# A change to a kernel

A Trainium2 kernel in Tile for eight cores. Each change is traced through the code before it is run; then its result is given, and at the end why.

## The inputs

From the reference program:

~~~python
D_MODEL = 1024
BATCH = 1
SEQ = 512
DEPTH = 2
GRID_W = 64
CTX_LEN = 256
N_MIXERS = 2
N_HEADS = 16
HEAD_DIM = D_MODEL // N_HEADS
D_FF = 2816
CONV_WIDTH = 31
WIN_R = 8
WIN_C = 16
N_MOD = 9
N_CONV_LAYERS = (DEPTH + 1) // 2
N_NA_LAYERS = DEPTH // 2
RMS_EPS = 1e-6
LN_EPS = 1e-5
MASK_VALUE = -1e30
kernel_name = 'hybrid_conformer_natten_dit_trunk'
_drawn_inputs = setup_float32
def setup_float32(seed: int = 0) -> dict:
    key = jax.random.key(0)
    ks = iter(jax.random.split(key, 32))
    def nrm(shape, scale):
        return jax.random.normal(next(ks), shape, jnp.float32) * scale
    D, F = D_MODEL, D_FF
    return {
        'x': nrm((BATCH, SEQ, D), 1.0),
        'c': nrm((BATCH, D), 1.0),
        'ctx': nrm((BATCH, CTX_LEN, D), 1.0),
        'c_ctx': nrm((D,), 1.0),
        'mod_w': nrm((DEPTH, D, N_MOD * D), 0.5 * D ** -0.5),
        'mod_b': nrm((DEPTH, N_MOD * D), 0.02),
        'norm_g': 1.0 + nrm((DEPTH, 3, D), 0.05),
        'ffn_w_gate': nrm((DEPTH, 2, D, F), D ** -0.5),
        'ffn_w_up': nrm((DEPTH, 2, D, F), D ** -0.5),
        'ffn_w_down': nrm((DEPTH, 2, F, D), F ** -0.5),
        'conv_w_pw1': nrm((N_CONV_LAYERS, D, 2 * D), D ** -0.5),
        'conv_b_pw1': nrm((N_CONV_LAYERS, 2 * D), 0.02),
        'conv_w_dw': nrm((N_CONV_LAYERS, CONV_WIDTH, D), CONV_WIDTH ** -0.5),
        'conv_b_dw': nrm((N_CONV_LAYERS, D), 0.02),
        'conv_ln_g': 1.0 + nrm((N_CONV_LAYERS, D), 0.05),
        'conv_ln_b': nrm((N_CONV_LAYERS, D), 0.02),
        'conv_w_pw2': nrm((N_CONV_LAYERS, D, D), D ** -0.5),
        'conv_b_pw2': nrm((N_CONV_LAYERS, D), 0.02),
        'na_w_qkv': nrm((N_NA_LAYERS, D, 3 * D), D ** -0.5),
        'na_b_qkv': nrm((N_NA_LAYERS, 3 * D), 0.02),
        'na_rpb': nrm((N_NA_LAYERS, N_HEADS, 2 * WIN_R - 1, 2 * WIN_C - 1), 0.1),
        'na_w_o': nrm((N_NA_LAYERS, D, D), D ** -0.5),
        'na_b_o': nrm((N_NA_LAYERS, D), 0.02),
        'final_g': 1.0 + nrm((D,), 0.05),
    }
def setup_float32(seed=0):
    import zlib
    import numpy as np
    out = dict(_drawn_inputs(seed))
    spreads = {}
    factors = {'norm_g': 3.039,
     'conv_b_pw1': 8.0,
     'conv_b_dw': 7.992,
     'conv_ln_g': 5.219,
     'conv_ln_b': 8.0,
     'conv_b_pw2': 8.0,
     'na_b_qkv': 8.0,
     'na_rpb': 8.0,
     'na_b_o': 8.0}
    for name, (base, spread) in spreads.items():
        noise = np.random.default_rng([zlib.crc32(name.encode()), seed]).standard_normal(out[name].shape)
        drawn = base * np.exp(spread * noise) if base else spread * noise
        out[name] = jnp.asarray(drawn.astype(out[name].dtype))
    for name, factor in factors.items():
        out[name] = (out[name] * factor).astype(out[name].dtype)
    return out
def setup_inputs():
    return {k: jnp.asarray(v).astype(jnp.bfloat16) for k, v in setup_float32(0).items()}
~~~

## The kernel

This version passes the check below.

~~~python
from collections import deque
from contextlib import ExitStack
import numpy as np
import ml_dtypes
from concourse import mybir
import concourse.bass as bass
BF = mybir.dt.bfloat16
F32 = mybir.dt.float32
U16 = mybir.dt.uint16
ACT = mybir.ActivationFunctionType
OP = mybir.AluOpType
AX = mybir.AxisListType
GROUPS = [list(range(8))]
RMS_EPS = 1e-6
LN_EPS = 1e-5
MASK_VALUE = -1e30
D = 1024
NT = 256
MSG = 264
FT = ((0, 128), (128, 128), (256, 96))
TAPS = 31
def input_shard_spec():
    a = ("core_a", "core_b", "hbm")
    return {
        "x": (None, None, a), "ctx": (None, None, a),
        "norm_g": (None, None, a),
        "ffn_w_gate": (None, None, None, a), "ffn_w_up": (None, None, None, a),
        "ffn_w_down": (None, None, a, None),
        "conv_w_dw": (None, None, a), "conv_b_dw": (None, a), "conv_ln_g": (None, a),
        "conv_ln_b": (None, a), "conv_w_pw2": (None, None, a), "conv_b_pw2": (None, a),
        "na_rpb": (None, a, None, None), "na_w_o": (None, None, a), "na_b_o": (None, a),
        "final_g": (a,),
    }
def _mask():
    out = np.zeros((128, 3, 8, 32), np.float32)
    for v, n in enumerate((0, 1, 3)):
        start = min(max(n * 16 - 8, 0), 32)
        for c in range(16):
            q0 = min(max(n * 16 + c - 8, 0), 48)
            kc = start + np.arange(32)
            row = np.where((kc >= q0) & (kc < q0 + 16), 0.0, MASK_VALUE)
            for r in range(8):
                out[127 - (16 * r + c), v] = row[None, :]
    return out.astype(ml_dtypes.bfloat16)
def kernel(tc, ins, outs):
    nc = tc.nc
    out = outs[0]
    ident_np = np.eye(128, dtype=np.float32).astype(ml_dtypes.bfloat16)
    const_np = np.concatenate([ident_np, ident_np[::-1]], axis=1)
    const_d = nc.inline_tensor(const_np, name="const_ident")
    mask_d = nc.inline_tensor(_mask().reshape(128, 768), name="const_mask")
    E = mybir.EngineType
    with ExitStack() as st:
        cpool = st.enter_context(tc.sbuf_pool(name="cpool", bufs=1))
        wpool = st.enter_context(tc.sbuf_pool(name="wpool", bufs=2))
        mpool = st.enter_context(tc.sbuf_pool(name="mpool", bufs=3))
        tpool = st.enter_context(tc.sbuf_pool(name="tpool", bufs=3))
        xpool = st.enter_context(tc.sbuf_pool(name="xpool", bufs=2))
        ppool = st.enter_context(tc.psum_pool(name="ppool", bufs=4))
        dpool = st.enter_context(tc.psum_pool(name="dpool", bufs=2))
        spool = st.enter_context(tc.psum_pool(name="spool", bufs=2))
        st.enter_context(tc.manual_schedule(engines={E.PE, E.Pool, E.SP, E.DVE, E.Activation}))
        load = nc.sync.dma_start
        xtok = cpool.tile([128, 6, 128], BF, name="xtok")
        load(out=xtok[:, 4:6, :], in_=ins["ctx"][0].rearrange("(t p) c -> p t c", p=128))
        load(out=xtok[:, 0:4, :], in_=ins["x"][0].rearrange("(t p) c -> p t c", p=128))
        pid = nc.sync.partition_id()
        crow = cpool.tile([16, 128], BF, name="crow")
        vrow = cpool.tile([24, 128], BF, name="vrow")
        lrow = cpool.tile([42, 128], BF, name="lrow")
        const = cpool.tile([128, 256], BF, name="const")
        vload = nc.scalar.dma_start
        vload(out=crow[0:8, :], in_=ins["c"][0].rearrange("(k c) -> k c", c=128))
        vload(out=crow[8:16, :], in_=ins["c_ctx"].rearrange("(k c) -> k c", c=128))
        vload(out=const[:], in_=const_d[:, :])
        vload(out=vrow[18:24, :], in_=ins["norm_g"].rearrange("i j c -> (i j) c"))
        pida = nc.scalar.partition_id()
        vload(out=vrow[0:18, :], in_=ins["mod_b"].rearrange("i (n c) -> (i n) c", c=D)[:, bass.ds(pida * 128, 128)])
        ident, flip = const[:, 0:128], const[:, 128:256]
        mod_w = ins["mod_w"].rearrange("i (k p) (n c) -> i n p k c", p=128, c=D)
        modw, ffw = {}, {}
        mine = lambda ap: ap[:, :, bass.ds(pid * 128, 128)]
        def load_mod(i, n):
            modw[i, n] = mpool.tile([128, 8, 128], BF, name=f"modw_{i}_{n}", tag="modw", bufs=6)
            return load(out=modw[i, n][:], in_=mine(mod_w[i, n]))
        def load_ffn(i, j):
            def part(which, h):
                if (i, j) not in ffw:
                    ffw[i, j] = (wpool.tile([128, 8, 352], BF, name=f"wg{i}{j}", tag="wg"),
                                 wpool.tile([128, 8, 352], BF, name=f"wu{i}{j}", tag="wu"),
                                 wpool.tile([128, 3, D], BF, name=f"wd{i}{j}", tag="wd"))
                t = ffw[i, j][which]
                if which < 2:
                    v = ins["ffn_w_up" if which else "ffn_w_gate"][i, j].rearrange("(k p) f -> p k f", p=128)
                    return load(out=t[:, 4 * h:4 * h + 4, :], in_=v[:, 4 * h:4 * h + 4, :])
                v = ins["ffn_w_down"][i, j]
                if h == 0:
                    return load(out=t[:, 0:2, :], in_=v[0:256, :].rearrange("(k p) c -> p k c", p=128))
                return load(out=t[0:96, 2, :], in_=v[256:352, :])
            return [lambda w=w, h=h: part(w, h) for w in range(3) for h in range(2)]
        load_mod(0, 1)
        load_mod(0, 0)
        def load_late():
            load(out=lrow[0:2, :], in_=ins["conv_b_pw1"][0].rearrange("(s c) -> s c", c=D)[:, bass.ds(pid * 128, 128)])
            for row, nm in ((2, "conv_b_dw"), (3, "conv_ln_g"), (4, "conv_ln_b"), (5, "conv_b_pw2"), (9, "na_b_o")):
                load(out=lrow[row:row + 1, :], in_=ins[nm][:, :])
            load(out=lrow[6:9, :], in_=ins["na_b_qkv"][0].rearrange("(s c) -> s c", c=D)[:, bass.ds(pid * 128, 128)])
            load(out=lrow[10:11, :], in_=ins["final_g"].rearrange("(o c) -> o c", o=1))
            load(out=lrow[11:42, :], in_=ins["conv_w_dw"][0])
        wpw1 = cpool.tile([128, 8, 2, 128], BF, name="wpw1")
        wpw2 = cpool.tile([128, 8, 128], BF, name="wpw2")
        wqkv = cpool.tile([128, 8, 3, 128], BF, name="wqkv")
        wo = cpool.tile([128, 8, 128], BF, name="wo")
        rp = cpool.tile([2, 512], BF, name="rp")
        mask = cpool.tile([128, 3, 256], BF, name="mask")
        wide = cpool.tile([128, 2, 8, 48], BF, name="wide")
        rpd = nc.dram_tensor("rpd", [2, 512], BF)
        nc.vector.memset(rp[:], 0.0)
        def load_cols(dst, src, s):
            return load(out=dst[:, :, s, :], in_=mine(src.rearrange("(k p) (s c) -> s p k c", p=128, c=D)[s]))
        def load_wide(h):
            for r in range(8):
                d = load(out=wide[16 * r:16 * r + 16, h, :, :], in_=bass.AP(rpd, h * 512 + 31 * r, [[1, 16], [31, 8], [1, 48]]))
            return d
        rows = lambda ap: ap.rearrange("(k p) c -> p k c", p=128)
        first = load_ffn(0, 0)
        queue = deque(
            [lambda n=n: load_mod(0, n) for n in (2, 3, 4)]
            + [lambda s=s: load_cols(wpw1, ins["conv_w_pw1"][0], s) for s in range(2)]
            + [lambda: load_mod(0, 5), lambda: load(out=wpw2[:], in_=rows(ins["conv_w_pw2"][0]))]
            + load_ffn(0, 1)
            + [lambda n=n: load_mod(0, n) for n in (6, 7)]
            + [lambda: load(out=rp[:, 16:481], in_=ins["na_rpb"][0].rearrange("h a b -> h (a b)")),
               lambda: load(out=rpd[:, :], in_=rp[:]),
               lambda: load_mod(0, 8), lambda: load_mod(1, 0), lambda: load_mod(1, 1),
               lambda: load(out=mask[:], in_=mask_d[:, :].rearrange("p (v f) -> p v f", v=3)),
               lambda: load_wide(0), lambda: load_wide(1)]
            + load_ffn(1, 0)
            + [lambda: load_mod(1, 2)]
            + [lambda s=s: load_cols(wqkv, ins["na_w_qkv"][0], s) for s in range(3)]
            + [lambda: load_mod(1, 3), lambda: load_mod(1, 4)]
            + [lambda: load(out=wo[:], in_=rows(ins["na_w_o"][0]))]
            + [lambda: load_mod(1, 5)]
            + load_ffn(1, 1)
            + [lambda n=n: load_mod(1, n) for n in (6, 7, 8)])
        order = mybir.DependencyInfo(mybir.DependencyClass.Sync, mybir.DependencyReason.DATA)
        def pump(after, n=1):
            for _ in range(min(n, len(queue))):
                d = queue.popleft()()
                tc.add_manual_dep(d.ins, after.ins.name, order, reason="load pacing")
        for f in first[0:2]:
            f()
        ones = cpool.tile([128, 1], BF, name="ones")
        nc.vector.memset(ones[:], 1.0)
        mhalf = cpool.tile([128, 4], F32, name="mhalf")
        nc.vector.memset(mhalf[:], -0.5)
        vec = cpool.tile([128, 66], F32, name="vec")
        p = spool.tile([128, 512], BF, name="vps", tag="sm")
        nc.tensor.transpose(p[:, 0:16], crow[:], ident[0:16, 0:16])
        scf = cpool.tile([128, 16], F32, name="scf")
        sc = cpool.tile([128, 2, 16], BF, name="sc")
        nc.scalar.activation(scf[:], p[:, 0:16], ACT.Silu)
        nc.vector.tensor_copy(sc[:, 0, :], scf[:])
        nc.vector.tensor_tensor(sc[:, 1, :], scf[:], sc[:, 0, :], op=OP.subtract)
        scv = sc[:].rearrange("p s (v k) -> p k (s v)", v=2)
        vcol = lambda r: vec[:, r:r + 1]
        MB, NG = 0, 18
        BPW1, BDW, LNG, LNB, BPW2, BQKV, BO, FG, WDW = 24, 26, 27, 28, 29, 30, 33, 34, 35
        xr = cpool.tile([128, 768], F32, name="xr")
        def load_x(t0, n):
            p = spool.tile([128, 512], BF, name="xps", tag="sm")
            for t in range(n):
                nc.tensor.transpose(p[:, t * 128:(t + 1) * 128], xtok[:, t0 + t, :], ident)
            nc.vector.tensor_copy(xr[:, t0 * 128:(t0 + n) * 128], p[:, 0:n * 128])
        mod = cpool.tile([128, 2, 9, 2], F32, name="mod")
        gsc = cpool.tile([128, 2, 3, 2], F32, name="gsc")
        hgate = cpool.tile([128, 2, 3, 2], F32, name="hgate")
        def make_mod(i, n):
            ps = spool.tile([128, 512], F32, name="mps", tag="sm")
            for k in range(8):
                nc.tensor.matmul(ps[:, 0:4], modw[i, n][:, k, :], scv[:, k, :], start=(k == 0), stop=(k == 7))
            nc.vector.tensor_scalar(mod[:, i, n, :], ps[:, 0:2], vcol(MB + 9 * i + n), None, op0=OP.add)
            nc.vector.tensor_tensor(mod[:, i, n, :], mod[:, i, n, :], ps[:, 2:4], op=OP.add)
            j = n // 3
            if n % 3 == 1:
                nc.vector.tensor_scalar(gsc[:, i, j, :], mod[:, i, n, :], 1.0, vcol(NG + 3 * i + j), op0=OP.add, op1=OP.mult)
            if n % 3 == 2:
                nc.vector.tensor_scalar(hgate[:, i, j, :], mod[:, i, n, :], 0.5, None, op0=OP.mult)
        load_x(4, 2)
        load_x(0, 4)
        xl = xr[:, 0:512].rearrange("p (r c) -> p r c", c=64)
        VIEW = {"X1": xr[:, 0:256], "X2": xr[:, 256:512], "C": xr[:, 512:768],
                "L": xl[:, :, 0:32], "R": xl[:, :, 32:64]}
        LANE = {"X1": 0, "X2": 1, "C": 2, "L": 0, "R": 1}
        def like(ap, g):
            return ap.rearrange("p (r c) -> p r c", c=32) if g in "LR" else ap
        def exchange(g, dst, src, **pattern):
            with tc.collective(replica_groups=GROUPS, shared_outs=[dst], sems=1, stream=LANE[g]) as cc:
                inc = cc.remote_dma_broadcast_einops(dst, src, remote_sem=cc.sems[0], **pattern)
                cc.wait_inc(cc.sems[0], inc, acquire=[dst])
        def gather(g, dst, src):
            exchange(g, dst.bitcast(U16), src.bitcast(U16), repeat="R p f -> S p R f")
        def halves(vals, cols):
            hi = tpool.tile([128, 2 * cols], BF, name="hi")
            lo = tpool.tile([128, 2 * cols], BF, name="lo")
            nc.vector.tensor_copy(hi[:], vals[:])
            nc.vector.tensor_tensor(lo[:], vals[:], hi[:], op=OP.subtract)
            return hi, lo
        def spread(g, parts, cols, name):
            ps = spool.tile([128, 512], F32, name="bps", tag="sm")
            for t in range(2 * cols):
                for s, h in enumerate(parts):
                    nc.tensor.matmul(ps[:, t * 128:(t + 1) * 128], h[:, t:t + 1].to_broadcast([128, 128]), ident, start=(s == 0), stop=(s == 1))
            sb = xpool.tile([128, cols * NT], F32, name=name, tag=f"spread{cols}_{LANE[g]}", bufs=1)
            nc.scalar.copy(sb[:], ps[:, 0:cols * NT])
            return sb
        def power(name, in_):
            n = in_.shape[1]
            r = tpool.tile([128, n], F32, name=name)
            nc.gpsimd.tensor_tensor(r[:], in_, mhalf[:, 0:n], op=OP.pow)
            return r
        def squares(g):
            sq = tpool.tile([128, NT], BF, name="sq")
            nc.scalar.activation(like(sq[:], g), VIEW[g], ACT.Square)
            return sq
        def sums(sq, dst):
            ps = spool.tile([128, 512], F32, name="ssps", tag="sm")
            for t in range(2):
                nc.tensor.matmul(ps[:, t:t + 1], sq[:, t * 128:(t + 1) * 128], ones[:], start=True, stop=True)
            nc.vector.tensor_copy(dst, ps[:, 0:2])
        def rms_of(sums):
            ss = tpool.tile([128, 2], F32, name="ss")
            nc.vector.tensor_reduce(ss[:], sums.rearrange("p r t -> p t r"), axis=AX.X, op=OP.add)
            nc.vector.tensor_scalar(ss[:], ss[:], 1.0 / D, RMS_EPS, op0=OP.mult, op1=OP.add)
            return power("rstd", ss[:])
        msgs = {}
        def norm_squares(g, i, j):
            msg = xpool.tile([128, MSG], BF, name=f"msg_{g}{i}{j}", tag=f"msg{LANE[g]}")
            msgs[g] = (msg, squares(g), f"{g}{i}{j}")
        def norm_scale(g, i, j):
            v = 1 if g == "C" else 0
            msg = msgs[g][0]
            last = nc.vector.tensor_scalar(like(msg[:, 0:NT], g), VIEW[g], gsc[:, i, j, v:v + 1], None, op0=OP.mult)
            nc.vector.tensor_copy(msg[:, NT:NT + 1], mod[:, i, 3 * j, v:v + 1])
            nc.vector.memset(msg[:, NT + 1:NT + 2], 0.0)
            nc.vector.memset(msg[:, NT + 6:MSG], 0.0)
            return last
        def pre_norm(g, i, j):
            norm_squares(g, i, j)
            norm_scale(g, i, j)
        def norm_sums(g):
            msg, sq, name = msgs[g]
            sums(sq, msg[:, NT + 2:NT + 6].bitcast(F32))
        def norm_gather(g):
            msg, sq, name = msgs[g]
            ev[g] = xpool.tile([128, 8, MSG], BF, name=f"ev_{name}", tag=f"ev{LANE[g]}", bufs=1)
            gather(g, ev[g][:], msg[:])
        def post_norm(g):
            norm_sums(g)
            norm_gather(g)
        def recv_norm(g, ev):
            r = rms_of(ev[:, :, NT + 2:NT + 6].bitcast(F32))
            return halves(r, 1)
        class Ffn:
            def __init__(self, g, i, j):
                self.g, self.i, self.j = g, i, j
                self.P = {}
                self.hid = None
            def mm(self, n):
                m, w = divmod(n, 2)
                mo, mw = FT[m]
                e, wt = ev[self.g], ffw[self.i, self.j][w]
                P = ppool.tile([128, 512], F32, name="P", tag="big")
                for k in range(8):
                    last = nc.tensor.matmul(P[:mw, 0:NT + 1], wt[:, k, mo:mo + mw], e[:, k, 0:NT + 1], start=(k == 0), stop=(k == 7))
                pump(last)
                self.P[n] = P
            def post(self, n):
                m, w = divmod(n, 2)
                mw, P, g = FT[m][1], self.P[n], self.g
                if self.hid is None:
                    self.hid = xpool.tile([128, 3, NT], BF, name=f"hid_{g}{self.i}{self.j}", tag=f"hid{LANE[g]}", bufs=1)
                t = tpool.tile([128, NT], F32, name="t")
                nc.vector.tensor_tensor(t[:mw], P[:mw, 0:NT], rb[g][:mw], op=OP.mult)
                if w == 0:
                    b = tpool.tile([128, 1], F32, name="b")
                    nc.vector.tensor_copy(b[:mw], P[:mw, NT:NT + 1])
                    self.sg = tpool.tile([128, NT], F32, name="sg")
                    nc.scalar.activation(self.sg[:mw], t[:mw], ACT.Silu, bias=b[:mw])
                else:
                    nc.vector.scalar_tensor_tensor(self.hid[:mw, m, :], t[:mw], P[:mw, NT:NT + 1], self.sg[:mw], op0=OP.add, op1=OP.mult)
            def up(self, first=0, hooks={}):
                for n in range(first, 6):
                    self.mm(n)
                    self.post(n)
                    if n in hooks:
                        hooks[n]()
            def down(self, hook=lambda: None):
                ffn_down(self.g, self.i, self.j, self.hid, hook)
        def ffn_down(g, i, j, hid, hook=lambda: None):
            wd = ffw[i, j][2]
            snd = xpool.tile([128, 8, NT], BF, name=f"snd_{g}{i}{j}", tag=f"snd{LANE[g]}", bufs=1)
            pss = [dpool.tile([128, 2, NT], F32, name="dn", tag="dn") for q in range(2)]
            def mms(ps, q, s, ms):
                for m in ms:
                    mw = FT[m][1]
                    nc.tensor.matmul(ps[:, s, :], wd[:mw, m, (2 * q + s) * 128:(2 * q + s + 1) * 128], hid[:mw, m, :], start=(m == 0), stop=(m == 2))
            mms(pss[0], 0, 0, (0, 1))
            mms(pss[1], 1, 0, (0, 1))
            for q in range(4):
                if q < 2:
                    ps = pss[q]
                    mms(ps, q, 0, (2,))
                else:
                    ps = dpool.tile([128, 2, NT], F32, name="dn", tag="dn")
                    mms(ps, q, 0, (0, 1, 2))
                mms(ps, q, 1, (0, 1, 2))
                nc.scalar.copy(snd[:, 2 * q:2 * q + 2, :], ps[:])
                if q == 1:
                    hook()
            rcv[g] = xpool.tile([128, 8, NT], BF, name=f"rcv_{g}{i}{j}", tag=f"rcv{LANE[g]}", bufs=1)
            exchange(g, rcv[g][:], snd[:], rearrange="R p S f -> S p R f")
        ev, rb, rcv, part = {}, {}, {}, {}
        def ffn_add(g):
            a4 = tpool.tile([128, 4, NT], BF, name="a4", bufs=2)
            a2 = tpool.tile([128, 2, NT], F32, name="a2", bufs=2)
            nc.vector.tensor_tensor(a4[:], rcv[g][:, 0:4, :], rcv[g][:, 4:8, :], op=OP.add)
            nc.vector.tensor_tensor(a2[:], a4[:, 0:2, :], a4[:, 2:4, :], op=OP.add)
            part[g] = a2
        def ffn_end(g, i, j):
            v = 1 if g == "C" else 0
            a2 = part[g]
            a1 = tpool.tile([128, NT], F32, name="a1", bufs=2)
            nc.vector.tensor_tensor(a1[:], a2[:, 0, :], a2[:, 1, :], op=OP.add)
            nc.vector.scalar_tensor_tensor(VIEW[g], like(a1[:], g), hgate[:, i, 2 * j:2 * j + 1, v], VIEW[g], op0=OP.mult, op1=OP.add)
        def send(g, i, j):
            pre_norm(g, i, j)
            post_norm(g)
        def recv_a(g):
            part[g, "r"] = recv_norm(g, ev[g])
        def recv_b(g):
            rb[g] = spread(g, part[g, "r"], 1, f"rb_{g}")
        def recv(g):
            recv_a(g)
            recv_b(g)
        def after(i, j):
            return (i, 1) if j == 0 else (i + 1, 0)
        def stream(blocks, first, before, after_last, hooks={}):
            prev = before
            for b, cur in enumerate(blocks):
                nxt = blocks[b + 1] if b + 1 < len(blocks) else None
                hk = dict(hooks.get(b, {}))
                cur.up(first, hk)
                if nxt:
                    nxt.mm(0)
                    recv_a(nxt.g)
                if prev:
                    ffn_add(prev[0])
                    ffn_end(*prev)
                if nxt:
                    cur.down(lambda: recv_b(nxt.g))
                    if prev:
                        pre_norm(prev[0], *after(*prev[1:]))
                    nxt.post(0)
                    nxt.mm(1)
                    nxt.post(1)
                    if prev:
                        post_norm(prev[0])
                    prev, first = (cur.g, cur.i, cur.j), 2
                else:
                    after_last(cur)
        for g in ("C", "X1", "X2"):
            norm_squares(g, 0, 0)
            norm_sums(g)
        p = spool.tile([128, 512], BF, name="vps", tag="sm")
        nc.tensor.transpose(p[:, 0:24], vrow[:], ident[0:24, 0:24])
        nc.vector.tensor_copy(vec[:, 0:24], p[:, 0:24])
        make_mod(0, 1)
        make_mod(0, 0)
        last = norm_scale("C", 0, 0)
        norm_gather("C")
        for f in first[2:6]:
            d = f()
            tc.add_manual_dep(d.ins, last.ins.name, order, reason="load pacing")
        load_late()
        norm_scale("X1", 0, 0)
        norm_scale("X2", 0, 0)
        recv_a("C")
        def late_vectors():
            p = spool.tile([128, 512], BF, name="vps", tag="sm")
            nc.tensor.transpose(p[:, 0:42], lrow[:], ident[0:42, 0:42])
            nc.vector.tensor_copy(vec[:, 24:66], p[:, 0:42])
        diag = cpool.tile([128, TAPS, 128], BF, name="diag")
        def make_diag(a, b):
            for w in range(a, b):
                nc.vector.tensor_scalar(diag[:, w, :], ident, vcol(WDW + w), None, op0=OP.mult)
        mods = lambda i, *ns: [make_mod(i, n) for n in ns]
        c00 = Ffn("C", 0, 0)
        c00.mm(0)
        recv_b("C")
        c00.post(0)
        norm_gather("X1")
        c00.mm(1)
        c00.post(1)
        def last00(cur):
            recv_a("C")
            pw1_mm("C", 1)
            cur.down(lambda: recv_b("C"))
            pre_norm("X1", 0, 1)
        up = {"X": cpool.tile([128, 512 + 30], BF, name="upx"), "C": cpool.tile([128, 256 + 30], BF, name="upc")}
        for k, n in (("X", 512), ("C", 256)):
            nc.gpsimd.memset(up[k][:, 0:15], 0.0)
            nc.gpsimd.memset(up[k][:, 15 + n:30 + n], 0.0)
        UPOS = {"X1": ("X", 0), "X2": ("X", 256), "C": ("C", 0)}
        pw1p = {}
        def pw1_mm(g, s):
            P = ppool.tile([128, 512], F32, name="A", tag="big")
            for k in range(8):
                nc.tensor.matmul(P[:, 0:NT + 1], wpw1[:, k, s, :], ev[g][:, k, 0:NT + 1], start=(k == 0), stop=(k == 7))
            pw1p[g, s] = P
        def pw1_post(g):
            A, B = pw1p[g, 0], pw1p[g, 1]
            bt = tpool.tile([128, 2], F32, name="bt")
            tg = tpool.tile([128, NT], F32, name="tgf")
            th = tpool.tile([128, NT], BF, name="th")
            ta = tpool.tile([128, NT], F32, name="taf")
            a = tpool.tile([128, NT], BF, name="a")
            nc.vector.tensor_scalar(bt[:, 1:2], B[:, NT:NT + 1], vcol(BPW1 + 1), 0.5, op0=OP.add, op1=OP.mult)
            nc.vector.tensor_tensor(tg[:], B[:, 0:NT], rb[g][:], op=OP.mult)
            nc.scalar.activation(th[:], tg[:], ACT.Tanh, bias=bt[:, 1:2], scale=0.5)
            nc.vector.tensor_scalar(bt[:, 0:1], A[:, NT:NT + 1], vcol(BPW1), None, op0=OP.add)
            nc.vector.tensor_tensor(ta[:], A[:, 0:NT], rb[g][:], op=OP.mult)
            nc.vector.tensor_scalar(a[:], ta[:], bt[:, 0:1], 0.5, op0=OP.add, op1=OP.mult)
            k, o = UPOS[g]
            nc.vector.scalar_tensor_tensor(up[k][:, 15 + o:15 + o + NT], th[:], 1.0, a[:], op0=OP.add, op1=OP.mult)
        uc, sevs, evv = {}, {}, {}
        cps = {}
        def conv(g, a=0, b=TAPS, hooks={}):
            k, o = UPOS[g]
            if a == 0:
                cps[g] = dpool.tile([128, 2, NT], F32, name="dn", tag="dn")
            for w in range(a, b):
                last = nc.tensor.matmul(cps[g][:, 0, :], diag[:, w, :], up[k][:, o + w:o + w + NT], start=(w == 0), stop=(w == TAPS - 1))
                if w in hooks:
                    hooks[w]()
            pump(last)
        def conv_post(g):
            ps = cps[g]
            u = xpool.tile([128, NT], BF, name=f"uc_{g}", tag=f"uc{LANE[g]}", bufs=1)
            sq = tpool.tile([128, NT], BF, name="csq")
            nc.vector.tensor_scalar(u[:], ps[:, 0, :], vcol(BDW), None, op0=OP.add)
            nc.scalar.activation(sq[:], ps[:, 0, :], ACT.Square, bias=vcol(BDW))
            uc[g] = (u, sq)
        def conv_sums(g):
            sp = spool.tile([128, 512], F32, name="ssps", tag="sm")
            for s, src in enumerate(uc[g]):
                for t in range(2):
                    nc.tensor.matmul(sp[:, 2 * s + t:2 * s + t + 1], src[:, t * 128:(t + 1) * 128], ones[:], start=True, stop=True)
            smsg = xpool.tile([128, 8], BF, name=f"smsg_{g}", tag=f"smsg{LANE[g]}", bufs=1)
            nc.vector.tensor_copy(smsg[:].bitcast(F32), sp[:, 0:4])
            sev = xpool.tile([128, 8, 8], BF, name=f"sev_{g}", tag=f"sev{LANE[g]}", bufs=1)
            gather(g, sev[:], smsg[:])
            sevs[g] = sev
        def ln_a(g):
            sev = sevs[g]
            s4 = tpool.tile([128, 4], F32, name="s4")
            nc.vector.tensor_reduce(s4[:], sev[:].bitcast(F32).rearrange("p r t -> p t r"), axis=AX.X, op=OP.add)
            mv = tpool.tile([128, 4], F32, name="mv")
            nc.vector.tensor_scalar(mv[:], s4[:], 1.0 / D, None, op0=OP.mult)
            m2 = tpool.tile([128, 2], F32, name="m2")
            nc.vector.tensor_tensor(m2[:], mv[:, 0:2], mv[:, 0:2], op=OP.mult)
            var = tpool.tile([128, 2], F32, name="var")
            nc.vector.scalar_tensor_tensor(var[:], mv[:, 2:4], LN_EPS, m2[:], op0=OP.add, op1=OP.subtract)
            r = power("lrstd", var[:])
            rn = tpool.tile([128, 4], F32, name="rn")
            nc.vector.tensor_copy(rn[:, 0:2], r[:])
            nc.vector.scalar_tensor_tensor(rn[:, 2:4], mv[:, 0:2], -1.0, r[:], op0=OP.mult, op1=OP.mult)
            part[g, "ln"] = halves(rn, 2)
        def ln_b(g):
            sb = spread(g, part[g, "ln"], 2, f"lnb_{g}")
            v1 = tpool.tile([128, NT], F32, name="v1")
            nc.vector.tensor_tensor(v1[:], uc[g][0][:], sb[:, 0:NT], op=OP.mult)
            v2 = tpool.tile([128, NT], F32, name="v2")
            nc.vector.tensor_tensor(v2[:], v1[:], sb[:, NT:2 * NT], op=OP.add)
            vm = xpool.tile([128, NT], BF, name=f"vm_{g}", tag=f"vm{LANE[g]}", bufs=1)
            nc.scalar.activation(vm[:], v2[:], ACT.Silu, bias=vcol(LNB), scale=vcol(LNG))
            e = xpool.tile([128, 8, NT], BF, name=f"evv_{g}", tag=f"rcv{LANE[g]}", bufs=1)
            gather(g, e[:], vm[:])
            evv[g] = e
        def proj(g, i, w, b):
            v = 1 if g == "C" else 0
            ps = ppool.tile([128, 512], F32, name="P", tag="big")
            e = evv[g]
            for k in range(8):
                nc.tensor.matmul(ps[:, 0:NT], w[:, k, :], e[:, k, :], start=(k == 0), stop=(k == 7))
            tmp = tpool.tile([128, NT], F32, name="ptmp")
            nc.vector.tensor_scalar(tmp[:], ps[:, 0:NT], vcol(b), mod[:, i, 5, v:v + 1], op0=OP.add, op1=OP.mult)
            nc.vector.tensor_tensor(VIEW[g], like(tmp[:], g), VIEW[g], op=OP.add)
        def run(*fs):
            return lambda: [f() for f in fs]
        stream([c00, Ffn("X1", 0, 0), Ffn("X2", 0, 0)], 2, None, last00,
               {0: {2: lambda: norm_gather("X2")},
                1: {2: lambda: mods(0, 2, 3, 4), 4: late_vectors},
                2: {2: lambda: make_diag(0, 8), 3: lambda: make_diag(8, 16), 4: lambda: make_diag(16, 24), 5: lambda: make_diag(24, 31)}})
        pw1_mm("C", 0)
        pw1_post("C")
        post_norm("X1")
        mods(0, 5, 6)
        def x2_end():
            ffn_add("X2")
            ffn_end("X2", 0, 0)
            recv_a("X1")
            pre_norm("X2", 0, 1)
        conv("C", hooks={2: x2_end, 24: lambda: post_norm("X2")})
        pw1_mm("X1", 1)
        conv_post("C")
        recv_b("X1")
        pw1_mm("X1", 0)
        conv_sums("C")
        pw1_post("X1")
        mods(0, 7, 8)
        recv_a("X2")
        pw1_mm("X2", 1)
        recv_b("X2")
        pw1_mm("X2", 0)
        ln_a("C")
        pw1_post("X2")
        conv("X1", 0, 16, {13: lambda: ln_b("C")})
        conv("X1", 16, TAPS)
        conv_post("X1")
        def c_ready():
            proj("C", 0, wpw2, BPW2)
            pre_norm("C", 0, 2)
        conv("X2", hooks={6: lambda: conv_sums("X1"), 20: c_ready})
        conv_post("X2")
        ln_a("X1")
        norm_sums("C")
        norm_gather("C")
        conv_sums("X2")
        ln_b("X1")
        recv_a("C")
        def x1_ready():
            proj("X1", 0, wpw2, BPW2)
            pre_norm("X1", 0, 2)
        def x2_ready():
            proj("X2", 0, wpw2, BPW2)
            pre_norm("X2", 0, 2)
        c01 = Ffn("C", 0, 1)
        c01.mm(0)
        recv_b("C")
        c01.post(0)
        c01.up(1, {1: run(lambda: ln_a("X2")), 2: run(x1_ready, lambda: ln_b("X2")), 4: lambda: post_norm("X1")})
        x2_ready()
        c01.down(lambda: recv_a("X1"))
        post_norm("X2")
        x101 = Ffn("X1", 0, 1)
        x101.mm(0)
        recv_b("X1")
        x101.post(0)
        def last10(cur):
            recv_a("C")
            qkv_mm("C", 1)
            cur.down(lambda: recv_b("C"))
            pre_norm("X1", 1, 1)
        bias = cpool.tile([128, 2, 3, 256], BF, name="bias")
        def make_bias():
            for h in range(2):
                for v, off in enumerate((16, 8, 0)):
                    nc.vector.tensor_tensor(bias[:, h, v, :].rearrange("p (j m) -> p j m", m=32), wide[:, h, :, off:off + 32],
                                            mask[:, v, :].rearrange("p (j m) -> p j m", m=32), op=OP.add)
        kT = cpool.tile([128, 768], BF, name="kT")
        qb = cpool.tile([128, 4, 8, 16], BF, name="qb")
        vb = cpool.tile([128, 4, 8, 32], BF, name="vb")
        vc = cpool.tile([128, NT], BF, name="vc")
        POS = {"X1": 0, "X2": 256, "C": 512}
        START = (0, 8, 24, 32)
        qkvp = {}
        def qkv_mm(g, s):
            ps = ppool.tile([128, 512], F32, name="G", tag="big")
            for k in range(8):
                nc.tensor.matmul(ps[:, 0:NT + 1], wqkv[:, k, s, :], ev[g][:, k, 0:NT + 1], start=(k == 0), stop=(k == 7))
            qkvp[g, s] = ps
        def qkv_post(g, s):
            ps = qkvp[g, s]
            bt = tpool.tile([128, 1], F32, name="bq")
            t = tpool.tile([128, NT], F32, name="tgf")
            if s == 0:
                nc.vector.tensor_scalar(bt[:], ps[:, NT:NT + 1], vcol(BQKV + s), 0.125, op0=OP.add, op1=OP.mult)
            else:
                nc.vector.tensor_scalar(bt[:], ps[:, NT:NT + 1], vcol(BQKV + s), None, op0=OP.add)
            nc.vector.tensor_tensor(t[:], ps[:, 0:NT], rb[g][:], op=OP.mult)
            rows = slice(0, 4) if g == "X1" else slice(4, 8)
            if s == 0:
                nc.scalar.activation(qb[:, :, rows, :].rearrange("p n r c -> p r n c"), t[:].rearrange("p (r n c) -> p r n c", r=4, n=4), ACT.Identity, bias=bt[:], scale=0.125)
            elif s == 1:
                nc.scalar.activation(kT[:, POS[g]:POS[g] + NT], t[:], ACT.Identity, bias=bt[:])
            elif g == "C":
                nc.scalar.activation(vc[:], t[:], ACT.Identity, bias=bt[:])
            else:
                tv = t[:].rearrange("p (r c) -> p r c", c=64)
                for n in range(4):
                    nc.vector.tensor_scalar(vb[:, n, rows, :], tv[:, :, START[n]:START[n] + 32], bt[:], None, op0=OP.add)
        kg = kT[:, 0:512].rearrange("p (r c) -> p r c", c=64)
        vtok = cpool.tile([128, 10, 128], BF, name="vtok")
        def vtrans(slots):
            p = spool.tile([128, 512], BF, name="vtps", tag="sm")
            for n, s in enumerate(slots):
                if s >= 8:
                    src = vc[:, (s - 8) * 128:(s - 7) * 128]
                else:
                    src = vb[:, s // 2, 4 * (s % 2):4 * (s % 2) + 4, :].rearrange("p r c -> p (r c)")
                nc.tensor.transpose(p[:, n * 128:(n + 1) * 128], src, ident)
            step = slots[1] - slots[0]
            nc.vector.tensor_copy(vtok[:, slots[0]:slots[-1] + 1:step, :], p[:, 0:len(slots) * 128].rearrange("p (n c) -> p n c", c=128))
        stream([x101, Ffn("X2", 0, 1), Ffn("C", 1, 0), Ffn("X1", 1, 0), Ffn("X2", 1, 0)], 1, ("C", 0, 1), last10,
               {0: {3: lambda: mods(1, 0, 1)}, 3: {2: lambda: mods(1, 2, 3, 4), 3: make_bias}})
        qkv_mm("C", 2)
        qkv_post("C", 1)
        qkv_post("C", 2)
        post_norm("X1")
        mods(1, 5, 6)
        vtrans((8, 9))
        ffn_add("X2")
        ffn_end("X2", 1, 0)
        recv_a("X1")
        pre_norm("X2", 1, 1)
        qkv_mm("X1", 2)
        recv_b("X1")
        post_norm("X2")
        qkv_mm("X1", 1)
        qkv_mm("X1", 0)
        for s in (2, 1, 0):
            qkv_post("X1", s)
        mods(1, 7, 8)
        vtrans((0, 2, 4, 6))
        recv_a("X2")
        qkv_mm("X2", 2)
        recv_b("X2")
        qkv_mm("X2", 1)
        qkv_mm("X2", 0)
        for s in (1, 0, 2):
            qkv_post("X2", s)
        om = {g: xpool.tile([128, NT], BF, name=f"om_{g}", tag=f"vm{LANE[g]}", bufs=1) for g in "LR"}
        pairs = [(n, h) for n in range(4) for h in range(2)]
        live = {}
        def scores(n, h):
            hs = slice(64 * h, 64 * h + 64)
            S = ppool.tile([128, 512], F32, name="S", tag="big")
            ql = qb[hs, n, :, :].rearrange("p r c -> p (r c)")
            nc.tensor.matmul(S[:, 0:256], ql, kg[hs, :, START[n]:START[n] + 32], start=True, stop=False)
            nc.tensor.matmul(S[:, 0:256], flip, bias[:, h, (0, 1, 1, 2)[n], :], start=False, stop=True)
            nc.tensor.matmul(S[:, 256:512], ql, kT[hs, 512:768], start=True, stop=True)
            nmx = tpool.tile([128, 1], F32, name="nmx")
            nc.vector.tensor_reduce(nmx[:], S[:], axis=AX.X, op=OP.max, negate=True)
            P = tpool.tile([128, 512], BF, name="Pr")
            sm = tpool.tile([128, 1], F32, name="sme")
            nc.scalar.activation(P[:], S[:], ACT.Exp, bias=nmx[:], accum_out=sm[:])
            rs = tpool.tile([128, 1], F32, name="rse")
            nc.vector.reciprocal(rs[:], sm[:])
            dg = tpool.tile([128, 128], BF, name="dg")
            nc.vector.tensor_scalar(dg[:], ident, rs[:], None, op0=OP.mult)
            live[n, h] = (P, dg)
        def values(n, h):
            hs = slice(64 * h, 64 * h + 64)
            P, dg = live[n, h]
            if h == 0:
                live[n] = dpool.tile([128, 2, NT], F32, name="dn", tag="dn")
            ops = live[n]
            T = ppool.tile([128, 512], F32, name="T", tag="big")
            for c in range(4):
                nc.tensor.matmul(T[:, c * 128:(c + 1) * 128], P[:, c * 128:(c + 1) * 128], dg[:], start=True, stop=True)
            PT = tpool.tile([128, 512], BF, name="PT")
            nc.scalar.copy(PT[:], T[:])
            live[n, h] = PT
        def outputs(n, h):
            hs = slice(64 * h, 64 * h + 64)
            PT, ops = live[n, h], live[n]
            for c in range(4):
                slot = 2 * n + c if c < 2 else 6 + c
                nc.tensor.matmul(ops[hs, 0, 0:128], vtok[:, slot, hs], PT[:, c * 128:(c + 1) * 128], start=(c == 0), stop=(c == 3))
            if h == 1:
                g = "LR"[n // 2]
                omv = om[g][:].rearrange("p (r c) -> p r c", c=32)
                nc.vector.tensor_copy(omv[:, :, 16 * (n % 2):16 * (n % 2) + 16], ops[:, 0, 0:128].rearrange("p (r c) -> p r c", c=16))
                if n % 2 == 1:
                    evv[g] = xpool.tile([128, 8, NT], BF, name=f"evo_{g}", tag=f"rcv{LANE[g]}", bufs=1)
                    gather(g, evv[g][:], om[g][:])
        for n in range(len(pairs) + 3):
            if n < len(pairs):
                scores(*pairs[n])
            if n == 0:
                vtrans((1, 3, 5, 7))
            if 2 <= n < len(pairs) + 2:
                values(*pairs[n - 2])
            if n >= 3:
                outputs(*pairs[n - 3])
        proj("L", 1, wo, BO)
        send("L", 1, 2)
        proj("R", 1, wo, BO)
        send("R", 1, 2)
        recv_a("L")
        ov = out[0].rearrange("(t r s c) d -> t s r c d", t=2, r=4, s=2, c=32)
        fe = {}
        fin = {}
        def final_end(g):
            ffn_end(g, 1, 1)
            y = tpool.tile([128, NT], BF, name="yf")
            nc.vector.tensor_scalar(like(y[:], g), VIEW[g], vcol(FG), None, op0=OP.mult)
            fin[g] = (y, squares(g))
        def final_send(g):
            y, sq = fin[g]
            msg = xpool.tile([128, 260], BF, name=f"fmsg_{g}", tag=f"fmsg{LANE[g]}", bufs=1)
            p = spool.tile([128, 512], BF, name="ftps", tag="sm")
            for t in range(2):
                nc.tensor.transpose(p[:, t * 128:(t + 1) * 128], y[:, t * 128:(t + 1) * 128], ident)
            nc.vector.tensor_copy(msg[:, 0:256], p[:, 0:256])
            sums(sq, msg[:, 256:260].bitcast(F32))
            fe[g] = xpool.tile([128, 8, 260], BF, name=f"fe_{g}", tag=f"ev{LANE[g]}", bufs=1)
            gather(g, fe[g][:], msg[:])
        def final_store(g):
            r = rms_of(fe[g][:, :, 256:260].bitcast(F32))
            o = xpool.tile([128, 2, D], BF, name=f"o_{g}", tag=f"o{LANE[g]}", bufs=1)
            for t in range(2):
                nc.vector.tensor_scalar(o[:, t, :].rearrange("p (r c) -> p r c", c=128), fe[g][:, :, t * 128:(t + 1) * 128], r[:, t:t + 1], None, op0=OP.mult)
                for q in range(4):
                    nc.sync.dma_start(out=ov[t, "LR".index(g), q], in_=o[32 * q:32 * q + 32, t, :])
        l11, r11 = Ffn("L", 1, 1), Ffn("R", 1, 1)
        l11.mm(0)
        recv_b("L")
        l11.post(0)
        l11.up(1)
        r11.mm(0)
        recv_a("R")
        l11.down(lambda: recv_b("R"))
        r11.post(0)
        r11.up(1)
        ffn_add("L")
        final_end("L")
        r11.down(lambda: final_send("L"))
        final_store("L")
        ffn_add("R")
        final_end("R")
        final_send("R")
        final_store("R")
~~~

## The check

Each version is built for the chip and then run in the instruction-level simulator with its race detector on. The run must end, and the outputs must be finite and agree with the reference within bounds. A version can fail by a data race, a semaphore race, a deadlock, NaN or inf, wrong values, a read of memory that it has not written, or a refusal by the build. The simulator fills memory that was never written with NaN and refuses most reads of bytes that still belong to an earlier tile. Tile gives a tile its slot at its first write; tiles of one tag take their slots in the order in which the code first writes them, while other ready work may be reordered; a deadlock over slots is found when the kernel is built.

## Change 1, to the kernel above

~~~diff
--- before.py
+++ after.py
@@ -127,20 +127,19 @@
         queue = deque(
             [lambda n=n: load_mod(0, n) for n in (2, 3, 4)]
             + [lambda s=s: load_cols(wpw1, ins["conv_w_pw1"][0], s) for s in range(2)]
-            + [lambda: load_mod(0, 5), lambda: load(out=wpw2[:], in_=rows(ins["conv_w_pw2"][0]))]
+            + [lambda n=n: load_mod(0, n) for n in (5, 6, 7)]
+            + [lambda: load(out=wpw2[:], in_=rows(ins["conv_w_pw2"][0]))]
             + load_ffn(0, 1)
-            + [lambda n=n: load_mod(0, n) for n in (6, 7)]
-            + [lambda: load(out=rp[:, 16:481], in_=ins["na_rpb"][0].rearrange("h a b -> h (a b)")),
+            + [lambda: load_mod(0, 8), lambda: load_mod(1, 0), lambda: load_mod(1, 1),
+               lambda: load(out=rp[:, 16:481], in_=ins["na_rpb"][0].rearrange("h a b -> h (a b)")),
                lambda: load(out=rpd[:, :], in_=rp[:]),
-               lambda: load_mod(0, 8), lambda: load_mod(1, 0), lambda: load_mod(1, 1),
                lambda: load(out=mask[:], in_=mask_d[:, :].rearrange("p (v f) -> p v f", v=3)),
                lambda: load_wide(0), lambda: load_wide(1)]
             + load_ffn(1, 0)
             + [lambda: load_mod(1, 2)]
             + [lambda s=s: load_cols(wqkv, ins["na_w_qkv"][0], s) for s in range(3)]
-            + [lambda: load_mod(1, 3), lambda: load_mod(1, 4)]
+            + [lambda n=n: load_mod(1, n) for n in (3, 4, 5)]
             + [lambda: load(out=wo[:], in_=rows(ins["na_w_o"][0]))]
-            + [lambda: load_mod(1, 5)]
             + load_ffn(1, 1)
             + [lambda n=n: load_mod(1, n) for n in (6, 7, 8)])
         order = mybir.DependencyInfo(mybir.DependencyClass.Sync, mybir.DependencyReason.DATA)
@@ -262,8 +261,9 @@
             r = rms_of(ev[:, :, NT + 2:NT + 6].bitcast(F32))
             return halves(r, 1)
         class Ffn:
-            def __init__(self, g, i, j):
+            def __init__(self, g, i, j, pace=(2, 3, 4)):
                 self.g, self.i, self.j = g, i, j
+                self.pace = pace
                 self.P = {}
                 self.hid = None
             def mm(self, n):
@@ -273,7 +273,8 @@
                 P = ppool.tile([128, 512], F32, name="P", tag="big")
                 for k in range(8):
                     last = nc.tensor.matmul(P[:mw, 0:NT + 1], wt[:, k, mo:mo + mw], e[:, k, 0:NT + 1], start=(k == 0), stop=(k == 7))
-                pump(last)
+                if n in self.pace:
+                    pump(last)
                 self.P[n] = P
             def post(self, n):
                 m, w = divmod(n, 2)
@@ -393,9 +394,12 @@
         diag = cpool.tile([128, TAPS, 128], BF, name="diag")
         def make_diag(a, b):
             for w in range(a, b):
-                nc.vector.tensor_scalar(diag[:, w, :], ident, vcol(WDW + w), None, op0=OP.mult)
+                if w % 2:
+                    nc.vector.tensor_scalar(diag[:, w, :], ident, vcol(WDW + w), None, op0=OP.mult)
+                else:
+                    nc.scalar.activation(diag[:, w, :], ident, ACT.Copy, scale=vcol(WDW + w))
         mods = lambda i, *ns: [make_mod(i, n) for n in ns]
-        c00 = Ffn("C", 0, 0)
+        c00 = Ffn("C", 0, 0, pace=(0, 1, 2, 3, 4))
         c00.mm(0)
         recv_b("C")
         c00.post(0)
@@ -443,7 +447,7 @@
                 last = nc.tensor.matmul(cps[g][:, 0, :], diag[:, w, :], up[k][:, o + w:o + w + NT], start=(w == 0), stop=(w == TAPS - 1))
                 if w in hooks:
                     hooks[w]()
-            pump(last)
+            pump(last, 3)
         def conv_post(g):
             ps = cps[g]
             u = xpool.tile([128, NT], BF, name=f"uc_{g}", tag=f"uc{LANE[g]}", bufs=1)
@@ -499,13 +503,13 @@
         def run(*fs):
             return lambda: [f() for f in fs]
         stream([c00, Ffn("X1", 0, 0), Ffn("X2", 0, 0)], 2, None, last00,
-               {0: {2: lambda: norm_gather("X2")},
-                1: {2: lambda: mods(0, 2, 3, 4), 4: late_vectors},
-                2: {2: lambda: make_diag(0, 8), 3: lambda: make_diag(8, 16), 4: lambda: make_diag(16, 24), 5: lambda: make_diag(24, 31)}})
+               {0: {2: lambda: norm_gather("X2"), 5: late_vectors},
+                1: {2: lambda: mods(0, 2, 3, 4), 3: lambda: make_diag(0, 3), 4: lambda: make_diag(3, 6), 5: lambda: make_diag(6, 9)},
+                2: {1: lambda: make_diag(9, 13), 2: lambda: make_diag(13, 17), 3: lambda: make_diag(17, 22), 4: lambda: make_diag(22, 27), 5: lambda: make_diag(27, 31)}})
         pw1_mm("C", 0)
         pw1_post("C")
         post_norm("X1")
-        mods(0, 5, 6)
+        mods(0, 5, 6, 7)
         def x2_end():
             ffn_add("X2")
             ffn_end("X2", 0, 0)
@@ -518,7 +522,6 @@
         pw1_mm("X1", 0)
         conv_sums("C")
         pw1_post("X1")
-        mods(0, 7, 8)
         recv_a("X2")
         pw1_mm("X2", 1)
         recv_b("X2")
@@ -549,7 +552,7 @@
         c01.mm(0)
         recv_b("C")
         c01.post(0)
-        c01.up(1, {1: run(lambda: ln_a("X2")), 2: run(x1_ready, lambda: ln_b("X2")), 4: lambda: post_norm("X1")})
+        c01.up(1, {1: run(lambda: ln_a("X2"), lambda: mods(0, 8)), 2: run(x1_ready, lambda: ln_b("X2")), 4: lambda: post_norm("X1")})
         x2_ready()
         c01.down(lambda: recv_a("X1"))
         post_norm("X2")
@@ -578,7 +581,8 @@
         def qkv_mm(g, s):
             ps = ppool.tile([128, 512], F32, name="G", tag="big")
             for k in range(8):
-                nc.tensor.matmul(ps[:, 0:NT + 1], wqkv[:, k, s, :], ev[g][:, k, 0:NT + 1], start=(k == 0), stop=(k == 7))
+                last = nc.tensor.matmul(ps[:, 0:NT + 1], wqkv[:, k, s, :], ev[g][:, k, 0:NT + 1], start=(k == 0), stop=(k == 7))
+            pump(last, 2 if g == "C" else 1)
             qkvp[g, s] = ps
         def qkv_post(g, s):
             ps = qkvp[g, s]
@@ -618,7 +622,7 @@
         qkv_post("C", 1)
         qkv_post("C", 2)
         post_norm("X1")
-        mods(1, 5, 6)
+        mods(1, 5)
         vtrans((8, 9))
         ffn_add("X2")
         ffn_end("X2", 1, 0)
@@ -631,7 +635,7 @@
         qkv_mm("X1", 0)
         for s in (2, 1, 0):
             qkv_post("X1", s)
-        mods(1, 7, 8)
+        mods(1, 6, 7, 8)
         vtrans((0, 2, 4, 6))
         recv_a("X2")
         qkv_mm("X2", 2)
~~~

### Trace

1. Hunks in order, without judgement.
   - Queue: `load_mod` entries for (0,5..7), (0,8), (1,0), (1,1), (1,5) move. This touches tag `modw` (6 slots) and the SP load order.
   - `Ffn.__init__` gains `pace=(2, 3, 4)`, and `mm` pumps only if `n in self.pace`.
   - `make_diag`: even taps go to `nc.scalar.activation(... ACT.Copy, scale=vcol(WDW + w))`, odd taps stay on `nc.vector`. It writes `diag[:, w, :]`.
   - `c00` gets `pace=(0, 1, 2, 3, 4)`.
   - `conv`: `pump(last, 3)` per call.
   - First `stream`: `late_vectors` moves to block 0, n=5. `make_diag` is split over block 1 (n=3,4,5) and block 2 (n=1..5).
   - `mods(0, 5, 6)` becomes `mods(0, 5, 6, 7)`, `mods(0, 7, 8)` is dropped, and `mods(0, 8)` enters the n=1 hook of `c01.up`.
   - `qkv_mm` pumps 2 for C and 1 otherwise.
   - `mods(1, 5, 6)` becomes `mods(1, 5)`, and `mods(1, 7, 8)` becomes `mods(1, 6, 7, 8)`.

2. The new queue, numbered: 1-3 mod 02,03,04; 4-5 wpw1; 6-8 mod 05,06,07; 9 wpw2; 10-15 ffn(0,1); 16-18 mod 08,10,11; 19 rp; 20 rpd; 21 mask; 22-23 wide; 24-29 ffn(1,0); 30 mod 12; 31-33 wqkv; 34-36 mod 13,14,15; 37 wo; 38-43 ffn(1,1); 44-46 mod 16,17,18. The total is 46.

3. Does fewer pumps leave a tile unloaded at its first use? First stream: `c00` pumps 1-5 (n=0..4), X1 pumps 6-8, X2 pumps 9-11. `mods(0, 2, 3, 4)` in block 1 needs 1-3, which are issued. `pw1_mm("C", 1)` needs item 5, issued at `c00.mm(4)`. `mods(0, 5, 6, 7)` needs 6-8, issued. `conv("C")` brings the count to 14, the two `conv("X1", ...)` calls to 17 and 20, and `conv("X2")` to 23. `proj("C", 0, wpw2, BPW2)` needs 9. `c01` needs 10-15. `mods(0, 8)` needs 16. All are issued.

4. Later counts: `c01` reaches 26, `x101` 29, `X2` (0,1) 32, C (1,0) 35, X1 (1,0) 38, X2 (1,0) 41. `mods(1, 0, 1)` needs 17-18. `Ffn("C", 1, 0).mm(0)` comes after 29, so ffn(1,0) is complete. `mods(1, 2, 3, 4)` at X1 n=2 needs 35, and 36 has just been pumped. `make_bias` needs 21-23. `qkv_mm("C", 1)` brings 43, `qkv_mm("C", 2)` brings 45, and `qkv_mm("X1", 2)` brings 46. `mods(1, 5)` needs 36, and `mods(1, 6, 7, 8)` follows 46. The queue drains, and every `modw` key exists before it is used.

5. Could a load wait for a slot whose reader comes later? The `modw` order is 01,00,02,03,04,05 and then 06 over 01, 07 over 00, 08 over 02, 10 over 03, 11 over 04, 12 over 05, 13 over 06, 14 over 07, 15 over 08, 16 over 10, 17 over 11, 18 over 12. Item 7 (06) is pumped after `make_mod(0, 1)`. Item 16 (08) comes during `conv("X1")`, after `mods(0, 2, 3, 4)`. Item 36 (15) comes after `mods(0, 8)`. Items 44-46 come after the reads of 10, 11 and 12. For `wg`/`wu`/`wd` with two slots, ffn(1,0) starts at item 24, after the last (0,0) down projection. ffn(1,1) starts at item 38 in X1 (1,0), after `Ffn("X2", 0, 1)` has run its down. No cycle appears.

6. `late_vectors` at block 0, n=5: its transpose reads `lrow`, loaded by `load_late()`, which is traced before `c00`. It writes `vec[:, 24:66]`, and the first `make_diag` is in block 1, so `vcol(WDW + w)` columns 35..65 are written first. `pw1_post` reads columns 24-25 later still.

7. Is the ScalarE form legal? `ident` is bf16 SBUF, the output is bf16 SBUF, and scale is a `[128,1]` fp32 column of `vec`. The Trainium skill's ScalarE page gives `func(scale * in + bias)` with scale as an immediate or a `[128,1]` per-partition operand. Scaling each identity row by its partition's value matches the VectorE form. Tile orders the two engines' writes before the matmul reads. This closes.

8. Does every tap get written? The hooks are block 1: (0,3), (3,6), (6,9); block 2: n=1 (9,13), n=2 (13,17), n=3 (17,22), n=4 (22,27), n=5 (27,31). On paper the ranges cover 0..30. Whether each hook fires depends on `up`: `for n in range(first, 6): self.mm(n); self.post(n); if n in hooks: hooks[n]()`.
   - The stream is called as `stream([c00, ...], 2, None, last00, ...)`, so block 0 has first=2 and n runs 2..5. Hooks 2 and 5 fire.
   - At the end of block 0, `prev, first = (cur.g, cur.i, cur.j), 2`. Block 1 therefore runs n=2..5, and hooks 2,3,4,5 fire.
   - The end of block 1 sets first=2 again. Block 2 (`X2`) runs n=2,3,4,5. Key 1 is never met.
   
   Does anything else call hook 1? The n=1 work for a following block is `nxt.mm(1)` and `nxt.post(1)` inside `stream`, neither of which consults `hooks`. So `make_diag(9, 13)` never runs.

9. Is `diag[:, 9:13, :]` written elsewhere? `diag` is created once in `cpool`, with no memset, and `make_diag` is its only writer. Taps 9, 10, 11 and 12 (512 bf16 columns, 1024 bytes per partition) are never written.

10. Who reads them? `conv("C", hooks=...)` runs `for w in range(0, 31)` with `nc.tensor.matmul(cps[g][:, 0, :], diag[:, w, :], up[k][...], ...)`. At w=9 it loads `diag[:, 9, :]` as the stationary operand: a read of bytes that no instruction wrote. This holds on every schedule, in all three conv groups. Memory never written holds NaN in the simulator, so if the read itself were let through, `cps["C"]` would become NaN and spread through `conv_post`.

11. Remaining place: the n=1 hook in `c01.up(1, {1: ...})` does fire, because `first` is 1 there. `ln_a("X2")` and `mods(0, 8)` run. `hgate[:, 0, 2, :]` from mod 08 is read by `ffn_end` for (0,1) in the second stream, after that. This closes.

12. Weighing: pacing, slots, operand legality and mod order hold. The certain fault is the dead hook key 1 in block 2, which leaves taps 9..12 of `diag` unwritten while `conv("C")` reads them. The unwritten read comes first, and NaN would be its consequence. The forecast is a failure by reading never-written memory.

Verdict before the run: it reads memory that it has not written, or goes out of bounds (chance of passing: 3 in 100).

### Result

The version read memory that it had not written, or went out of bounds.

~~~text
concourse.bass_interp.WorkerFailure: Worker process crashed during simulation: 1 (exit code 1), 2 (exit code 1), 3 (exit code 1), 4 (exit code 1), 5 (exit code 1), 6 (exit code 1), 7 (exit code 1), 8 (exit code 1)
Worker 1 raised RuntimeError: Attempt to read data for sbuf tensor diag_266 (id: 43) accessed memory that's uninitialized
(The other workers' errors are in this exception's `raised`, and on stderr.)
~~~

## Trying a fix

Step 8 of the trace found this fault: block 2 of the first `stream` starts at n=2, so hook key 1 never fires and `make_diag(9, 13)` is skipped. The message names `diag_266` as uninitialized, which is the tile of steps 9 and 10, whose taps 9 to 12 `conv` reads. A repair can call those four taps under a key that fires.

~~~diff
--- before.py
+++ after.py
@@ -506,5 +506,5 @@
                {0: {2: lambda: norm_gather("X2"), 5: late_vectors},
                 1: {2: lambda: mods(0, 2, 3, 4), 3: lambda: make_diag(0, 3), 4: lambda: make_diag(3, 6), 5: lambda: make_diag(6, 9)},
-                2: {1: lambda: make_diag(9, 13), 2: lambda: make_diag(13, 17), 3: lambda: make_diag(17, 22), 4: lambda: make_diag(22, 27), 5: lambda: make_diag(27, 31)}})
+                2: {2: lambda: make_diag(9, 17), 3: lambda: make_diag(17, 22), 4: lambda: make_diag(22, 27), 5: lambda: make_diag(27, 31)}})
         pw1_mm("C", 0)
         pw1_post("C")
~~~

Block 2 runs n=2 to 5, so `make_diag(9, 17)` fires at n=2 and the ranges 0-3, 3-6, 6-9, 9-17, 17-22, 22-27 and 27-31 cover all 31 taps before `conv("C")`. No tile or load is added. The remaining risk is a fault that the early stop hid: the new pacing over the `modw` and weight slots, or the ScalarE copy with a per-partition scale. The recounted loads all precede their uses, so a pass is likely. Chance of passing: 88 in 100.

The patched version passed the check.

The run confirms that the patched version passes the check; it was not run on a chip. The patch cures the fault: all 31 taps now have a writer. It adds no order for its own sake and keeps every hunk of the change, giving up only the separate n = 1 group, whose four taps join the hook at n = 2. The pacing and ScalarE hunks passed together, so neither is proven alone.

## Why change 1 failed

The rule that decides is the check's refusal of memory that no instruction has written. Before the change, block 2 hung `make_diag` on keys 2 to 5 alone, all inside `for n in range(first, 6)` with `first` at 2, so the four ranges covered every tap.

A chip would be harmed too (not run): by the code, the conv matmuls would multiply by whatever SBUF held there, giving wrong or non-finite sums.

The trace in hindsight. The forecast was right. Step 8 decided it; steps 9 and 10, which tie the dead key to the taps and their reader, hold.

One slip, without effect: step 1 lists the load of (0,5) among those that move, but it is the sixth entry of the queue before and after.

The failing run got past the build, where a deadlock over slots is found, which bears out step 5 on that point. It left the pacing of steps 3 and 4 open beyond the refused read; the patched version, which leaves the pacing untouched and passes, settles it for the simulator.

To carry over. When work is hung on a loop's index through a dictionary, check each key against the range the loop really runs for that block, since a key outside that range drops its work silently.
